# A change to a kernel

A Trainium2 kernel in raw Bass. Each change is traced through the code before it is run; then its result is given, and at the end why.

## The inputs

From the reference program:

~~~python
D_MODEL = 1024
BATCH = 1
SEQ = 512
DEPTH = 2
EPS_RMS = 1e-6
EPS_LN = 1e-5
W_CONV = D_MODEL
CONV_K = 31
W_POOL = D_MODEL
POOL_WINDOWS = (2, 4, 8, 16)
POOL_GROUPS = len(POOL_WINDOWS)
POOL_GW = W_POOL // POOL_GROUPS
W_EVEN_IN = 3 * W_CONV + 2 * W_POOL
W_EVEN_MIX = W_CONV + W_POOL
LRU_HEADS = 12
LRU_HD = 128
W_LRU = LRU_HEADS * LRU_HD
LRU_CONV_K = 4
LRU_C = 8.0
N_EVEN = (DEPTH + 1) // 2
N_ODD = DEPTH // 2
N_A_LAYERS = DEPTH // 2
N_B_LAYERS = DEPTH - N_A_LAYERS
SSM_GROUP = 16
SSM_GROUPS = D_MODEL // SSM_GROUP
SSM_STATE = 64
SSM_CHUNK = 128
DT_MIN = 1e-3
DT_MAX = 1e-1
HEAD_DIM = 64
N_HEADS = D_MODEL // HEAD_DIM
N_KV_HEADS = N_HEADS // 4
GQA_GROUP = N_HEADS // N_KV_HEADS
WINDOW = 128
ATTN_BLOCK = 128
ROPE_THETA = 500000.0
ROT_DIM = HEAD_DIM // 4
D_FF = 4 * D_MODEL
PLE_DIM = 256
RMS_EPS = 1e-6
NEG_INF = -1e30
_drawn_inputs = setup_inputs
def setup_inputs(seed=0):
    out = dict(first_inputs(seed))
    for name, value in second_inputs(seed + 1).items():
        if name != "x":
            out[name + "_2"] = value
    return out
def setup_inputs(seed=0):
    import zlib
    import numpy as np
    out = dict(_drawn_inputs(seed))
    spreads = {}
    factors = {'norm_even': 4.147,
     'conv_a_b': 8.0,
     'ln_a_g': 8.0,
     'ln_a_b': 8.0,
     'pool_b': 8.0,
     'norm_odd': 6.184,
     'b_rg': 8.0,
     'b_ig': 8.0,
     'norm_mix_2': 6.611,
     'ssm_lambda_re_2': 64.0,
     'ssm_log_dt_2': 2.714,
     'ssm_b_re_2': 3.684,
     'ssm_b_im_2': 3.704,
     'ssm_c_re_2': 3.753,
     'ssm_c_im_2': 3.718,
     'kv_norm_2': 8.0,
     'attn_sinks_2': 24.665,
     'norm_ple_2': 8.0,
     'norm_final_2': 7.99}
    for name, (base, spread) in spreads.items():
        noise = np.random.default_rng([zlib.crc32(name.encode()), seed]).standard_normal(out[name].shape)
        drawn = base * np.exp(spread * noise) if base else spread * noise
        out[name] = __import__('jax').numpy.asarray(drawn.astype(out[name].dtype))
    for name, factor in factors.items():
        out[name] = (out[name] * factor).astype(out[name].dtype)
    return out
~~~

## The kernel

This version passes the check below. Parts that the changes do not touch are left out, as marked.

~~~python
import itertools
import math
from collections import deque
from contextlib import ExitStack
import numpy as np
import concourse.bass as bass
from concourse import mybir
F32 = mybir.dt.float32
F32R = mybir.dt.float32r
ALU = mybir.AluOpType
ACT = mybir.ActivationFunctionType
AX = mybir.AxisListType
T = 512
# ... lines 14 to 31 left out
CC = {"ident": 0, "rot": 128, "mask": 256, "cnt": 512, "iota": 576}
# ... lines 33 to 60 left out
    out += [("wq", 0, n) for n in Q_AT.values()] + [("proj1", 0, h) for h in PJ_AT.values()]
    return out + [("wo", 0, n) for n in range(8)]
ORDER = ([EVEN_UNIT[k](c) for k, c in EVEN] + [ODD_UNIT[k](c) for k, c in ODD]
         + [("glu", 0, n + 8 * (1 - g)) for n in range(8) for g in range(2)]
         + [("proj0", 0, h) for h in range(2)] + mlp_units(0) + [("gate0", 0, n) for n in range(8)]
# ... lines 66 to 71 stand in the diff
        self.nc, self.ctx, self.known = nc, ctx, known
        self.handle, self.count, self.value = {}, {}, {}
    def sem(self, name):
        if name not in self.handle:
            self.handle[name] = self.ctx.enter_context(self.nc.semaphore(name))
            self.count[name] = 0
        return self.handle[name]
    def inc(self, name, key, by=1):
        s = self.sem(name)
        self.count[name] += by
        assert (name, key) not in self.value, (name, key)
        self.value[name, key] = self.count[name]
        return s, by
    def at(self, name, key):
        s = self.sem(name)
        assert self.known is None or (name, key) in self.known, (name, key)
        return s, self.known[name, key] if self.known else 1
class Banks:
    def __init__(self, aps):
        self.queue, self.bank = deque((ap, None) for ap in aps), {}
    def take(self, key, freed_by):
        ap, before = self.queue.popleft()
        self.queue.append((ap, (freed_by, key)))
        self.bank[key] = ap
# ... lines 96 to 105 stand in the diff
    def sb(name, shape, dt=F32, c=ctx):
        return c.enter_context(nc.sbuf_tensor(name, shape, dt))
    H = sb("H", [128, 8, T])
    RAW = sb("RAW", [128, NR, 1024])
    WH = sb("WH", [128, NS, 1024], F32R)
    WL = sb("WL", [128, NS, 1024], F32R)
    VE = sb("VE", [128, NV])
    CO = sb("CO", [128, NCC])
    MEAN = sb("MEAN", [128, 128])
# ... lines 115 to 117 left out
    SM = sb("SM", [128, 16])
    SP4 = sb("SP4", [128, 2, 12])
    SM2 = sb("SM2", [128, 25])
    G12 = sb("G12", [128, 2, 8])
# ... lines 122 to 125 left out
    P0h, P0l = sb("P0h", [128, 8, T], F32R), sb("P0l", [128, 8, T], F32R)
    ACC = sb("ACC", [128, T])
    psum = [ctx.enter_context(nc.psum_tensor(f"B{i}", [128, 512], F32)) for i in range(8)]
    banks = Banks(psum[:6])
# ... lines 130 to 158 left out
    CA = sb("CA", [128, 3, 2, 4, 5, 32], F32, scope)
    sb("gap0", [128, 256], F32, scope)
    U4 = sb("U4", [128, 4, 4, 128], F32, scope)
    BX = sb("BX", [128, 2, 32, 32], F32, scope)
    TT = sb("TT", [128, 3, 4, 128], F32, scope)
    RHO = [sb("RHO0", [128, 4, 128], F32, scope)]
    MT = sb("MT", [128, 2, 2, 4, 128], F32, scope)
    PX = sb("PX", [128, 8, 2, 4, 128], F32, scope)
# ... lines 167 to 173 left out
    KT = sb("KT", [128, 2, T], F32, scope)
    V = sb("V", [128, 4, 256], F32, scope)
# ... lines 176 to 182 left out
    Q = sb("Q", [128, 8, T], F32, sub)
# ... lines 184 to 191 left out
    def tmp(i):
        return TMP[:, i, 0:T]
    flat = TMP[:, :, :].rearrange("p a b -> p (a b)")
    DI = flat[0:32, 6 * 576:6 * 576 + 1024].rearrange("p (g h) -> p g h", h=32)
    def fetch(sp, i):
        if i >= NR:
            sp.wait_ge(*at("w_lo", i - NR))
        sp.dma_start(RAW[:, i % NR, :], D["w"][i, :, :]).then_inc(*inc(f"w_raw{i % NR}", i, 16))
    upto = {"hi": 0, "lo": 0}
    def highs(act, end):
        while upto["hi"] < min(end, len(ORDER)):
            high(act, upto["hi"])
            upto["hi"] += 1
    def lows(pool, end):
        while upto["lo"] < min(end, len(ORDER)):
            low(pool, upto["lo"])
            upto["lo"] += 1
    def high(act, i):
        act.wait_ge(*at(f"w_raw{i % NR}", i))
        if i >= NS:
            act.wait_ge(*at("unit", ORDER[i - NS]))
        act.activation(WH[:, i % NS, :], RAW[:, i % NR, :], ACT.Copy).then_inc(*inc("w_hi", i))
    def low(pool, i):
        pool.wait_ge(*at("w_hi", i))
        pool.tensor_tensor(WL[:, i % NS, :], RAW[:, i % NR, :], WH[:, i % NS, :].bitcast(F32),
                           ALU.subtract).then_inc(*inc("w_lo", i))
    def weights(i):
        return WH[:, i % NS, :], WL[:, i % NS, :]
    def mm3(pe, out, wh, wl, xh, xl, start, stop):
        pe.matmul(out, wh, xh, start=start, stop=False)
        pe.matmul(out, wl, xh, start=False, stop=False)
        return pe.matmul(out, wh, xl, start=False, stop=stop)
    def linear(pe, what, xh, xl, chunks, freed_by, ready=None, half=None):
        i = IDX[what]
        wh, wl = weights(i)
        b, before = banks.take(what, freed_by)
        pe.wait_ge(*at("w_lo", i))
        if before:
# ... lines 230 to 236 stand in the diff
                half()
        last.then_inc(*inc("unit", what))
    ACC2 = {"even": 5, "ln": 5}
    def acc2(k):
        return tmp(ACC2.get(k, 8))
    def square(act, k, c, src, fast=False):
        step = 2 if fast else 1
        dst = ACC[:, :] if c == 0 else acc2(k) if fast and c == 1 else tmp(c % 2)
        if fast and c % 2 and c > 3:
            act.wait_ge(*at("acc2", (k, c - 2)))
        elif not (fast and c % 2) and c - 2 >= step:
            act.wait_ge(*at("acc", (k, c - 2)))
        act.activation(dst, src, ACT.Square).then_inc(*inc("sq", (k, c)))
    def add_square(pool, k, c, fast=False):
# ... lines 251 to 254 left out
        if c > step:
            pool.wait_ge(*at("acc", (k, c - step)))
        pool.tensor_tensor(ACC[:, :], ACC[:, :], tmp(c % 2), ALU.add).then_inc(*inc("acc", (k, c)))
    def add_square2(dve, k, c):
# ... lines 259 to 261 left out
        dve.tensor_tensor(acc2(k), acc2(k), tmp(1), ALU.add).then_inc(*inc("acc2", (k, c)))
    def stat_sums(pe, k, fast=False):
        b, before = banks.take(("sums", k), "stat_ms")
        if before:
            pe.wait_ge(*at(*before))
        pe.wait_ge(*at("acc", (k, 6 if fast else 7)))
# ... lines 268 to 270 left out
        for j in range(4):
            for i, x in enumerate(sums):
                last = pe.matmul(b[:, j:j + 1], x[:, j * 128:j * 128 + 128], MEAN[:, 0:1],
                                 start=i == 0, stop=i == len(sums) - 1)
        last.then_inc(*inc("stat_sums", k))
    def stat_mean(dve, k, eps=1e-6):
        dve.wait_ge(*at("stat_sums", k))
        dve.tensor_scalar(SM[:, 4:8], banks.bank["sums", k][:, 0:4], eps, None, ALU.add).then_inc(
# ... lines 279 to 282 left out
    def stat_spread(pe, k):
        b, before = banks.take(("spread", k), "ln_n" if k == "ln" else "rs")
# ... lines 285 to 287 left out
        for j in range(4):
            last = pe.transpose(b[:, j * 128:j * 128 + 128], SM[:, 8 + j:9 + j].to_broadcast([128, 128]), ident)
        last.then_inc(*inc("stat_spread", k))
    NORMS = ["even", "ln", "odd", "final", "mix", "mlp0", "ple0", "att", "mlp1", "ple1", "out"]
    def rs(k):
        return RS[:, NORMS.index(k) % 2, :]
    def stat_copy(act, k):
        act.wait_ge(*at("stat_spread", k))
        act.activation(rs(k), banks.bank["spread", k][:, :], ACT.Copy).then_inc(*inc("rs", ("spread", k)))
    def scaled(dve, out, what, k):
        dve.wait_ge(*at("unit", what))
        dve.wait_ge(*at("rs", ("spread", k)))
# ... lines 300 to 302 left out
    def split_lo(dve, k, c, dst, src, hi):
        dve.wait_ge(*at("x_hi", (k, c)))
        dve.tensor_tensor(dst, src, hi.bitcast(F32), ALU.subtract).then_inc(*inc("x_lo", (k, c)))
    def split_lo_scaled(dve, k, c, dst, src, g, hi):
        dve.wait_ge(*at("x_hi", (k, c)))
        dve.scalar_tensor_tensor(dst, src, g, hi.bitcast(F32), ALU.mult, ALU.subtract).then_inc(*inc("x_lo", (k, c)))
    def add_to_h(dve, what, n, key, before=None):
        dve.wait_ge(*at("unit", what))
        if before:
            dve.wait_ge(*at("h", before))
        dve.tensor_tensor(H[:, n, :], H[:, n, :], banks.bank[what][:, :], ALU.add).then_inc(*inc("h", key))
    def even_what(n):
        return EVEN_UNIT[EVEN[n][0]](EVEN[n][1])
    def sp_start(sp):
        sp.dma_start(VE[:, :], D["vecs"]).then_inc(*inc("ld_vecs", 0, 16))
        fetch(sp, 0)
        for c in range(8):
            sp.dma_start(H[:, c, :], D["xT"][c]).then_inc(*inc(f"ld_h{c}", c, 16))
            if c in (1, 4):
                fetch(sp, 1 + c // 4)
        sp.dma_start(CO[:, :], D["consts"]).then_inc(*inc("ld_consts", 0, 16))
    def chunk(c):
        return UP[:, c, 30:]
    def pe_even(pe):
        for n, (kind, c) in enumerate(EVEN):
# ... lines 328 to 331 left out
            elif kind == "P":
                i = IDX[what]
                wh, wl = weights(i)
                pe.wait_ge(*at("w_lo", i))
                for g in range(2):
                    for j in range(2):
# ... lines 338 to 340 left out
                        for kc in range(2):
                            ws = slice(((g * 2 + kc) * 2 + j) * 128, ((g * 2 + kc) * 2 + j) * 128 + 128)
                            x = 4 * c + 2 * g + kc
                            pe.wait_ge(*at("d_lo", x))
                            last = mm3(pe, b[:, :], wh[:, ws], wl[:, ws], E2h[:, x, :], E2l[:, x, :], kc == 0, kc == 1)
                        if (g, j) == (1, 1):
                            last.then_inc(*inc("unit", what))
                        else:
                            last.then_inc(*inc("unit", ("yb", o)))
# ... lines 350 to 401 left out
        what = even_what(n)
# ... lines 403 to 439 left out
        for key, dst, g in outs:
# ... lines 441 to 479 left out
    def dve_even_follow(dve, n, s):
        kind, c = EVEN[n]
        what = even_what(n)
# ... lines 483 to 489 left out
            dve.tensor_tensor(chunk(c), banks.bank[what][:, :], tmp(2 + c % 2), ALU.mult).then_inc(*inc("evac_d", what))
# ... lines 491 to 514 left out
        elif kind == "K" and s == 0:
# ... lines 516 to 526 left out
            elif c == 6:
                dve.wait_ge(*at("stat_spread", "ln"))
                for i in range(10):
                    if i < 8:
                        dve.tensor_tensor(chunk(i), chunk(i), banks.bank["spread", "ln"][:, :], ALU.mult).then_inc(
                            *inc("ln_n", i if i < 7 else ("spread", "ln")))
                    if 1 <= i < 9:
# ... lines 534 to 536 left out
                        if i == 1:
                            dve.wait_ge(*at("unit", ("pool", 0, 1)))
# ... lines 539 to 575 left out
    def pool_even_follow(pool, n, s):
        kind, c = EVEN[n]
        what = even_what(n)
        if kind == "G" and s == 0:
# ... lines 580 to 583 left out
            pool.wait_ge(*at("rs", ("spread", "even")))
            pool.tensor_tensor(t, t, rs("even"), ALU.mult).then_inc(*inc("glu_sig", c))
        elif kind == "B" and s == 0:
            g = c // 2
            src = 4 + c % 2
            pool.wait_ge(*at("evac_d", what))
            pool.wait_ge(*at("win_zero", 0))
            for lv in range(g + 1):
                sh = 1 << lv
                last = lv == g
# ... lines 594 to 615 left out
    def odd_what(n):
        return ODD_UNIT[ODD[n][0]](ODD[n][1])
    def pe_odd(pe):
        for i in range(2):
            banks.add(CB[i], ("x_lo", ("ya", 6 + i)))
        for n, (kind, c) in enumerate(ODD):
            what = odd_what(n)
            i = IDX[what]
            wh, wl = weights(i)
            if kind in "XG":
                linear(pe, what, P0h, P0l, range(8), "evac_d", "odd" if n == 0 else None)
            elif kind == "O":
                linear(pe, what, Yh, Yl, range(8), "h", "y" if c == 0 else None)
            elif kind == "R":
                pe.wait_ge(*at("w_lo", i))
                for h in range(4 * c, 4 * c + 4):
                    pe.wait_ge(*at("x_lo", ("xc", h)))
                    for j, r in enumerate("ri"):
                        b, before = banks.take((r, h), "evac_a")
                        pe.wait_ge(*at(*before))
                        ws = slice((h % 4) * 256 + 128 * j, (h % 4) * 256 + 128 * j + 128)
                        last = mm3(pe, b[:, :], wh[:, ws], wl[:, ws], Yh[:, h, :], Yl[:, h, :], True, True)
                        last.then_inc(*inc("unit", what if (h % 4, j) == (3, 1) else (r, h)))
            else:
                pe.wait_ge(*at("w_lo", i))
                for j in range(2):
                    b, before = banks.take(("q4", 2 * c + j), "h")
                    pe.wait_ge(*at(*before))
                    for kc in range(4):
                        if n == len(ODD) - 4 and j == 0:
                            pe.wait_ge(*at("x_lo", ("y", 8 + kc)))
                        ws = slice((4 * j + kc) * 128, (4 * j + kc) * 128 + 128)
                        last = mm3(pe, b[:, :], wh[:, ws], wl[:, ws], Yh[:, 8 + kc, :], Yl[:, 8 + kc, :], kc == 0, kc == 3)
                    last.then_inc(*inc("unit", what if j else ("q4", 2 * c)))
# ... lines 650 to 652 left out
                stat_spread(pe, "odd")
    def unit_key_ri(r, h):
        return ("rgig", 0, h // 4) if (r, h % 4) == ("i", 3) else (r, h)
    def act_odd(act):
# ... lines 657 to 663 stand in the diff
        kind, c = ODD[n]
        what = odd_what(n)
        if kind == "X" and s == 0:
            if c == 1:
                stat_copy(act, "odd")
# ... lines 669 to 678 left out
        elif kind == "R" and s == 0:
            for h in range(4 * c, 4 * c + 4):
                act.wait_ge(*at("unit", unit_key_ri("r", h)))
                if h > 3:
                    act.wait_ge(*at("scan", h - 4))
                act.activation(GT[:, h % 4, :], banks.bank["r", h][:, :], ACT.Sigmoid,
                               bias=vec("b_rg", h)).then_inc(*inc("evac_a", ("r", h)))
                act.wait_ge(*at("unit", unit_key_ri("i", h)))
                if h > 7:
                    act.wait_ge(*at("x_lo", ("y", h - 8)))
                act.activation(IX[:, h % 8, :], banks.bank["i", h][:, :], ACT.Sigmoid,
                               bias=vec("b_ig", h)).then_inc(*inc("evac_a", ("i", h)))
        elif kind == "R" and s == 1:
            for h in range(4 * c, 4 * c + 4):
                act.wait_ge(*at("ix", h))
                act.wait_ge(*at("x_lo", ("xc", h)))
# ... lines 695 to 700 left out
        elif kind == "G" and s == 0:
            act.wait_ge(*at("evac_d", what))
            act.activation(tmp(4 + c % 2), tmp(2 + c % 2), ACT.Sigmoid).then_inc(*inc("g_sig", c))
# ... lines 704 to 710 left out
        elif kind == "Q" and s == 0:
            for i in (2 * c, 2 * c + 1):
                act.wait_ge(*at("h", ("q4", i)))
                if i > 1:
                    act.wait_ge(*at("acc", ("final", max(i - 2, 1))))
                    act.wait_ge(*at("acc2", ("final", i - 2)))
                act.activation(tmp(i % 2), H[:, i, :], ACT.Square).then_inc(*inc("sq", ("final", i)))
# ... lines 718 to 721 left out
    def xc_first(act, h):
        act.wait_ge(*at("evac_d", ("in_odd", 0, h)))
# ... lines 724 to 737 left out
        for _ in table:
            pass
    def dve_odd_follow(dve, n, s):
        kind, c = ODD[n]
        what = odd_what(n)
        if kind == "X" and s == 0:
            if c == 0:
                return
            if c == 1:
                stat_mean(dve, "odd")
                dve.wait_ge(*at("xp_zero", 0))
                scaled(dve, XP[:, 0, 3:], odd_what(0), "odd").then_inc(*inc("evac_d", odd_what(0)))
            scaled(dve, XP[:, c % 2, 3:], what, "odd").then_inc(*inc("evac_d", what))
# ... lines 751 to 780 left out
        elif kind == "G" and s == 0:
            scaled(dve, tmp(2 + c % 2), what, "odd").then_inc(*inc("evac_d", what))
        elif kind == "G" and s == 1:
# ... lines 784 to 786 left out
            dve.tensor_tensor(ix, ix, tmp(4 + c % 2), ALU.mult).then_inc(*inc("g_y", c))
# ... lines 788 to 797 left out
        elif kind == "Q" and s == 0:
            for i in (2 * c, 2 * c + 1):
                dve.wait_ge(*at("unit", what if i % 2 else ("q4", i)))
                dve.wait_ge(*at("h", ("out_odd", 0, i)))
                dve.tensor_tensor(H[:, i, :], H[:, i, :], banks.bank["q4", i][:, :], ALU.add).then_inc(*inc("h", ("q4", i)))
            if c > 0:
                for i in (2 * c - 2, 2 * c - 1):
                    weighted_square(dve, i)
            if c == 0:
                dve_zeros(dve)
# ... lines 808 to 822 stand in the diff
            stat_root(pool, "odd")
        elif kind == "R" and s == 0:
            for h in range(4 * c, 4 * c + 4):
                pool.wait_ge(*at("evac_a", ("i", h)))
                pool.wait_ge(*at("xc", h))
                ix = IX[:, h % 8, :]
                pool.tensor_tensor(ix, ix, XC[:, h % 7, :], ALU.mult).then_inc(*inc("ix", h))
        elif kind == "R" and s == 2:
            for h in range(4 * c, 4 * c + 4):
                pool.wait_ge(*at("lru_n", h))
                t = GT[:, h % 4, :]
                pool.tensor_scalar(t, t, -1.0, 1.0, ALU.mult, ALU.add).then_inc(*inc("lru_a", h))
        elif kind == "G" and s == 0:
            pool.wait_ge(*at("evac_d", what))
            pool.wait_ge(*at("scan", c))
            ix = IX[:, c % 8, :]
            pool.tensor_tensor(ix, tmp(2 + c % 2), ix, ALU.mult).then_inc(*inc("g_x", c))
        elif kind == "O" and s == 1:
            if c in PX_AT:
                in_products(pool, PX_AT[c])
        elif kind == "Q" and s == 0:
            for i in (2 * c, 2 * c + 1):
                if 0 < i < 7:
                    pool.wait_ge(*at("sq", ("final", i)))
                    if i > 1:
# ... lines 848 to 855 stand in the diff
        return SPT[:, SC[n]:SC[n] + 32]
    def v3(ap):
        return ap.rearrange("p (g h) -> p g h", h=16)
    def act_params(act, part):
# ... lines 860 to 871 left out
    def dve_params(dve):
        number = itertools.count(1)
        done = {"par": 0}
        def key(name):
            done["par"] = name or next(number)
# ... lines 877 to 927 left out
        for _ in range(12):
# ... lines 929 to 970 left out
        u0 = v3(tmp(8))
# ... lines 972 to 983 left out
    def dve_turns(dve, q):
        x, y = SIN[:, q, :, :], COS[:, q, :, :]
        if q == 0:
            dve.wait_ge(*at("unit", ("in_odd", 0, 23)))
            dve.wait_ge(*at("par", "bb"))
        turns = FT[:, 0, 4 * q:4 * q + 4].unsqueeze(2).to_broadcast([128, 4, 128])
        steps = CO[:, CC["iota"]:CC["iota"] + 128].unsqueeze(1).to_broadcast([128, 4, 128])
        dve.tensor_tensor(x, turns, steps, ALU.mult).then_inc(*inc("turns", (q, 0)))
# ... lines 992 to 1007 left out
    def act_px_zero(act, q):
        if q == 0:
            act.wait_ge(*at("scan", 11))
        elif q == 2:
            act.wait_ge(*at("x_lo", ("y", 11)))
# ... lines 1013 to 1015 left out
    def dve_zeros(dve):
        dve.wait_ge(*at("unit", ("out_odd", 0, 7)))
# ... lines 1018 to 1021 left out
    def act_b(act):
        act.wait_ge(*at("bx_zero", 0))
        act.wait_ge(*at("par", "bb"))
        for r in range(2):
            for par in range(2):
                ps = slice(64 * par, 64 * par + 64)
# ... lines 1028 to 1032 left out
    def in_products(pool, q):
# ... lines 1034 to 1044 left out
        if q > 3:
            pool.wait_ge(*at("ca", CA_BEFORE[q]))
        for i, (x, y) in enumerate(((0, 0), (1, 1), (0, 1), (1, 0))):
            pool.tensor_tensor(products(q)[i], pw(x), b_(y), ALU.mult).then_inc(*inc("in_prod", (q, i)))
    def in_sums(eng, q):
        t = products(q)
        eng.wait_ge(*at("px_zero", q))
        eng.wait_ge(*at("in_prod", (q, 3)))
        for r, op in ((0, ALU.subtract), (1, ALU.add)):
            for par in range(2):
                ps = slice(64 * par, 64 * par + 64)
# ... lines 1056 to 1062 stand in the diff
        a, b, c = (SPT[:, o + 320 * i:o + 320 * i + 320].rearrange("p (g m h) -> p g m h", g=4, m=5) for i in range(3))
        def product(out, n, r, i):
            x = v3(SPT[:, SC[n]:SC[n] + 512])[:, 4 * q:4 * q + 4, :].unsqueeze(2).to_broadcast([128, 4, 5, 16])
            y = PW[:, r, :, 4 * q:4 * q + 4].rearrange("p m g -> p g m").unsqueeze(3).to_broadcast([128, 4, 5, 16])
            pool.tensor_tensor(out, x, y, ALU.mult).then_inc(*inc("ca_prod", (q, i)))
        def total(r, x, y, op, i):
            pool.wait_ge(*at("ca_prod", (q, i)))
            for par in range(2):
                ps = slice(64 * par, 64 * par + 64)
                pool.tensor_tensor(CA[ps, z, r, :, :, 16 * par:16 * par + 16], x[ps], y[ps], op).then_inc(
                    *(inc("ca", q) if r and par else inc("ca_part", (q, r, par))))
        if q:
            pool.wait_ge(*at("ca", q - 1))
        else:
            pool.wait_ge(*at("par", "bb"))
        for p in (4, 5, 6, 7):
# ... lines 1079 to 1091 stand in the diff
    def weighted_square(dve, c):
        dve.wait_ge(*at("sq", ("final", c)))
        if c == 0:
            dve.wait_ge(*at("par", "bb"))
            dve.tensor_scalar(tmp(8), tmp(0), G12[:, 1, 0:1], None, ALU.mult).then_inc(*inc("acc2", ("final", 0)))
        else:
            dve.wait_ge(*at("acc2", ("final", c - 1)))
            dve.scalar_tensor_tensor(tmp(8), tmp(c % 2), G12[:, 1, c:c + 1], tmp(8), ALU.mult, ALU.add).then_inc(
                *inc("acc2", ("final", c)))
    def pe_norms(pe):
        b, before = banks.take(("sums", "final"), "stat_ms")
        pe.wait_ge(*at(*before))
        pe.wait_ge(*at("acc", ("final", 6)))
        pe.wait_ge(*at("acc2", ("final", 6)))
        for j in range(4):
            ts = slice(128 * j, 128 * j + 128)
            pe.matmul(b[:, 2 * j:2 * j + 1], ACC[:, ts], MG[:, 0:1], start=j == 0, stop=False)
            pe.matmul(b[:, 2 * j + 1:2 * j + 2], tmp(8)[:, ts], MG[:, 0:1], start=False, stop=False)
        pe.wait_ge(*at("sq", ("final", 7)))
# ... lines 1111 to 1117 stand in the diff
            last = pe.transpose(b[:, j * 128:j * 128 + 128], SM2[:, 20 + j:21 + j].to_broadcast([128, 128]), ident)
        last.then_inc(*inc("stat_spread", "mix"))
        b, before = banks.take(("spread", "final"), "rs")
        pe.wait_ge(*at(*before))
        for j in range(4):
            last = pe.transpose(b[:, j * 128:j * 128 + 128], SM2[:, 16 + j:17 + j].to_broadcast([128, 128]), ident)
        last.then_inc(*inc("stat_spread", "final"))
    def dve_norms(dve):
        b = banks.bank["sums", "final"]
        dve.wait_ge(*at("stat_sums", "final"))
        dve.tensor_scalar(SM2[:, 8:12], b[:, 0:8:2], 1e-6, None, ALU.add).then_inc(*inc("first_ms", 0))
        dve.wait_ge(*at("first_ms", 0))
        dve.scalar_tensor_tensor(SM2[:, 12:16], SM2[:, 8:12], 1e-6, b[:, 1:8:2], ALU.mult, ALU.add).then_inc(
            *inc("stat_ms", ("sums", "final")))
    def pool_norms(pool):
# ... lines 1133 to 1158 stand in the diff
            for pr in (1, 3):
                o, x = copy_u4(j, pr)
# ... lines 1161 to 1167 stand in the diff
                sp.wait_ge(*at("y_mm", q - 4))
            for j in range(4):
                src = D["u"][q].rearrange("(a h) j c -> j h a c", a=4)[j]
                sp.dma_start(U4[32 * j:32 * j + 32, q % 4, :, :], src).then_inc(
                    *inc(f"u4_in{q % 4}", q if j == 3 else (q, j), 16))
    def pe_transposes(pe, q):
        pe.wait_ge(*at("px", q))
        for r in range(2):
            b, before = banks.take(("mt", q, r), "mt")
            pe.wait_ge(*at(*before))
            for g in range(4):
                last = pe.transpose(b[:, g * 128:g * 128 + 128], PX[:, q, r, g, :], ident)
            last.then_inc(*inc("px_t", (q, r)))
    def act_transposes(act, q):
        if q > 1:
            act.wait_ge(*at("v_mm", (q - 2, 1)))
        for r in range(2):
            act.wait_ge(*at("px_t", (q, r)))
            act.activation(MT[:, q % 2, r, :, :].rearrange("p a b -> p (a b)"), banks.bank["mt", q, r][:, :],
                           ACT.Copy).then_inc(*inc("mt", ("mt", q, r)))
    def pe_toeplitz(pe, q):
        z = q % 3
        b, before = banks.take(("tt", q), "tt_copy")
# ... lines 1191 to 1194 left out
        for g in range(4):
            for r in range(2):
                last = pe.matmul(b[0:32, 128 * g:128 * g + 128], BX[:, r, 4 * q + g, :],
                                 CA[:, z, r, g, 0:4, :].rearrange("p m h -> p (m h)"), start=r == 0, stop=r == 1)
        last.then_inc(*inc("tt_mm", q))
    def diagonal(dve, q):
        k0 = four(banks.bank["tt", q][0:32, :])[:, :, 0:32]
        dve.wait_ge(*at("tt_mm", q))
        if q == 0:
            dve.wait_ge(*at("direct", 0))
        dve.tensor_tensor(k0, k0, DI[:, 4 * q:4 * q + 4, :], ALU.add).then_inc(*inc("tt_d", q))
    def act_toeplitz(act, q):
# ... lines 1207 to 1211 left out
        bv = four(banks.bank["tt", q][0:32, :])
        for j in range(4):
            act.activation(TT[32 * j:32 * j + 32, z, :, 32 * j:128], bv[:, :, 0:128 - 32 * j], ACT.Copy).then_inc(
                *inc("tt_copy", ("tt", q) if j == 3 else (q, j)))
    def pe_v(pe, q):
        for r in range(2):
            b, before = vbanks.take(("v", q, r), "state")
# ... lines 1219 to 1225 stand in the diff
            for g in range(4):
                last = pe.matmul(b[:, 128 * g:128 * g + 128], MT[:, q % 2, r, g, :], U4[:, q % 4, g, :], start=True, stop=True)
            last.then_inc(*inc("v_mm", (q, r)))
    def act_decay(act, q):
        if q > 1:
            act.wait_ge(*at("scan_z", (q - 2, 1)))
        elif q == 0:
            act.wait_ge(*at("x_lo", ("y", 11)))
        z = RHO[q % 2][:, :, :]
        act.activation(z, FT[:, 1, 4 * q:4 * q + 4].unsqueeze(2).to_broadcast([128, 4, 128]), ACT.Copy).then_inc(
            *inc("decay_all", q))
        act.wait_ge(*at("decay_all", q))
        act.activation(z[:, :, 0:1], z[:, :, 0:1], ACT.Copy, scale=0.0).then_inc(*inc("decay", q))
    def dve_turn_in(dve, q):
        c, s = (t[:, q, :, :].rearrange("p g c -> p (g c)") for t in (COS, SIN))
        vr, vi = (banks.bank["v", q, r][:, :] for r in range(2))
        t0, t1 = tmp(2), tmp(3)
# ... lines 1243 to 1259 left out
    def dve_scan(dve, q):
        rho = RHO[q % 2][:, :, :].rearrange("p g c -> p (g c)")
        dve.wait_ge(*at("decay", q))
        for r in range(2):
            v = banks.bank["v", q, r][:, :]
            dve.wait_ge(*at("turn_in", (q, 4 + r)))
            dve.tensor_tensor_scan(v, rho, v, 0.0, ALU.mult, ALU.add).then_inc(*inc("scan_z", (q, r)))
    def dve_turn_out(dve, q):
        c, s = (t[:, q, :, :].rearrange("p g c -> p (g c)") for t in (COS, SIN))
        zr, zi = (banks.bank["v", q, r][:, :] for r in range(2))
        t0, t1 = tmp(2), tmp(3)
# ... lines 1271 to 1284 left out
        elif q == 0:
            dve.wait_ge(*at("x_lo", ("y", 11)))
        dve.tensor_tensor(xr, zr, t1, ALU.subtract).then_inc(*inc("state", ("v", q, 0)))
        dve.wait_ge(*at("turn_out", (q, 3)))
# ... lines 1289 to 1295 stand in the diff
        for g in range(4):
            pe.matmul(b[:, 128 * g:128 * g + 128], TT[:, z, g, :], U4[:, q % 4, g, :], start=True, stop=False)
            for r in range(2):
                last = pe.matmul(b[:, 128 * g + 1:128 * g + 128], CA[:, z, r, g, 1:5, :].rearrange("p m h -> p (m h)"),
                                 X[:, q % 2, r, g, 0:127], start=False, stop=r == 1)
        last.then_inc(*inc("y_mm", q))
    def g_buf(q):
        return tmp(4 + q % 2)
    def act_y(act, q):
        act.wait_ge(*at("y_mm", q))
        if q > 1:
            act.wait_ge(*at("g_lo", ("g", q - 2)))
        b = banks.bank["y", q]
        for i in range(4):
            for pr in range(4):
                o, x = g_buf(q)[32 * pr:32 * pr + 32, i:T:4], b[32 * i:32 * i + 32, 128 * pr:128 * pr + 128]
                act.activation(o, x, ACT.Gelu_apprx_tanh).then_inc(
                    *inc("y_gelu", ("y", q) if (i, pr) == (3, 3) else (q, i, pr)))
        act.wait_ge(*at("y_gelu", ("y", q)))
        split_hi(act, "g", q, P0h[:, q, :], g_buf(q))
    def pool_y(pool, q):
# ... lines 1317 to 1362 stand in the diff
        dve_u4(dve)
        dve_u(dve, 1)
        diagonal(dve, 0)
        for q in range(8):
# ... lines 1367 to 1381 stand in the diff
                if CA_BEFORE[p] == q:
                    in_products(pool, p)
# ... lines 1384 to 1392 stand in the diff
                gate = ("glu", 0, 8 + n)
                highs(act, IDX[gate] + 4)
                act.wait_ge(*at("unit", gate))
                if n > 1:
                    act.wait_ge(*at("h", ("glu", n - 2)))
                act.activation(tmp(2 + n % 2), banks.bank[gate][:, :], ACT.Sigmoid).then_inc(*inc("evac_a", gate))
                highs(act, IDX[gate] + 5)
            if n > 0:
                norm_in_act(act, "mlp0", n - 1, [("mlp0", P1h, vec("norm_mlp", n - 1))], ("glu", n - 1))
    def dve_glu(dve):
        for n in range(9):
            if n < 8:
                value = ("glu", 0, n)
                s = tmp(2 + n % 2)
                if n == 0:
                    dve.wait_ge(*at("rs", ("spread", "final")))
                    dve.wait_ge(*at("ssm_u", 7))
                dve.scalar_tensor_tensor(H[:, n, :], H[:, n, :], vec("final_norm", n), rs("final"), ALU.mult,
                                         ALU.mult).then_inc(*inc("h", ("final", n)))
                dve.wait_ge(*at("unit", value))
                dve.wait_ge(*at("evac_a", ("glu", 0, 8 + n)))
                dve.tensor_tensor(s, s, banks.bank[value][:, :], ALU.mult).then_inc(*inc("evac_d", value))
                dve.wait_ge(*at("evac_d", value))
                dve.wait_ge(*at("h", ("final", n)))
                dve.tensor_tensor(H[:, n, :], H[:, n, :], s, ALU.add).then_inc(*inc("h", ("glu", n)))
            if n > 0:
                split_lo_scaled(dve, "mlp0", n - 1, P1l[:, n - 1, :], H[:, n - 1, :], vec("norm_mlp", n - 1),
# ... lines 1420 to 1438 left out
    def pe_proj(pe, l, h):
        what = (f"proj{l}", 0, h)
        wh, wl = weights(IDX[what])
        xh, xl = p_split(l, 0)
        pe.wait_ge(*at("w_lo", IDX[what]))
        for n in range(4):
# ... lines 1445 to 1447 left out
            for kc in range(2):
                if h == 0 and n == 0:
                    pe.wait_ge(*at("x_lo", (("p", l), kc)))
                ws = slice((n * 2 + kc) * 128, (n * 2 + kc) * 128 + 128)
                last = mm3(pe, b[:, :], wh[:, ws], wl[:, ws], xh[:, kc, :], xl[:, kc, :], kc == 0, kc == 1)
            last.then_inc(*inc("unit", what if n == 3 else ("pj", l, c)))
    def act_proj(act, l, h):
        for n in range(4):
            c = 4 * h + n
            act.wait_ge(*at("unit", (f"proj{l}", 0, h) if n == 3 else ("pj", l, c)))
            act.activation(PJ[:, c, :], banks.bank["pj", l, c][:, :], ACT.Copy).then_inc(*inc("evac_a", ("pj", l, c)))
# ... lines 1459 to 1494 left out
    def act_hidden(act, l, q, c):
        s = mlp_tmp(q, c)
        act.wait_ge(*at("evac_d", (f"up{l}", 0, 8 * q + c)))
        act.activation(mlp_split(l, q)[0][:, c, :], s, ACT.Square)
        act.activation(s, s, ACT.Square).then_inc(*inc("x_hi", ((f"hidden{l}", q), c)))
    def dve_hidden(dve, l, q, c):
        what = (f"up{l}", 0, 8 * q + c)
        dve.wait_ge(*at("unit", what))
        dve.wait_ge(*at("rs", ("spread", f"mlp{l}")))
        dve.scalar_tensor_tensor(mlp_tmp(q, c), banks.bank[what][:, :], 0.0, rs(f"mlp{l}"), ALU.max,
                                 ALU.mult).then_inc(*inc("evac_d", what))
# ... lines 1506 to 1607 left out
        what = rope_what(key)
# ... lines 1609 to 1614 left out
        b, before = banks.take(("rot", key), "rope_m")
# ... lines 1616 to 1633 left out
    def pe_values(pe, hf):
        what = ("wv", 0, hf)
        wh, wl = weights(IDX[what])
        pe.wait_ge(*at("w_lo", IDX[what]))
        for tb in range(4):
            if hf == 0:
                _, before = banks.take(("v", tb), "evac_a")
                pe.wait_ge(*at(*before))
            o = banks.bank["v", tb][:, 0:256]
            for kc in range(4):
                c = 4 * hf + kc
                ts, ws = slice(128 * tb, 128 * tb + 128), slice(256 * kc, 256 * kc + 256)
                pe.matmul(o, P2h[:, c, ts], wh[:, ws], start=c == 0, stop=False)
                pe.matmul(o, P2h[:, c, ts], wl[:, ws], start=False, stop=False)
                last = pe.matmul(o, P2l[:, c, ts], wh[:, ws], start=False, stop=c == 7)
# ... lines 1649 to 1661 left out
    def pe_scores(pe, n):
        kv, blk, k0, nk, p_ = place(n)
        ks = slice(128 * blk - 128 + k0, 128 * blk + 128)
        for hp in range(2):
# ... lines 1666 to 1668 left out
            for j in range(2):
                c = 4 * (kv // 2) + 2 * hp + j
                last = pe.matmul(b[:, 256 * j:256 * j + nk], Q[p_, c, 128 * blk:128 * blk + 128], KT[p_, kv // 2, ks],
# ... lines 1672 to 1723 left out
    def pe_weights(pe, n):
        for hf in halves(n):
            b, before = banks.take(("wt", n, hf), "evac_a")
            pe.wait_ge(*at(*before))
            for h in range(4):
# ... lines 1729 to 1731 left out
                last = pe.transpose(b[:, 128 * h:128 * h + 128], s_head(n, h)[:, o:o + 128], ident)
# ... lines 1733 to 1739 left out
    def pe_out(pe, n):
        kv, blk, k0, nk, p_ = place(n)
        b, before = banks.take(("o", n), "x_lo")
# ... lines 1743 to 1745 left out
        for i, hf in enumerate(halves(n)):
            pe.wait_ge(*at("evac_a", ("wt", n, hf)))
            last = pe.matmul(b[p_, :], V[:, blk - 1 + hf, 64 * kv:64 * kv + 64], wt_buf(n, hf), start=i == 0,
# ... lines 1749 to 1884 left out
    def dve_end(dve):
        stat_mean(dve, "out")
        dve.wait_ge(*at("rs", ("spread", "out")))
# ... lines 1888 to 1933 left out
    def gpsimd(pool):
# ... lines 1935 to 1938 left out
        lows(pool, IDX[("proj0", 0, 1)] + 4)
# ... lines 1940 to 1945 left out
    def sync(sp):
        sp_start(sp)
        for i in range(NR, len(ORDER)):
            fetch(sp, i)
# ... lines 1950 to 1957 stand in the diff
                    sp.dma_start(p_buf(0, kc), D["pT"][0][:, kc, :]).then_inc(*inc(f"ld_p{kc}", 0, 16))
                sp.wait_ge(*at("unit", ("glu", 0, 8)))
                sp.dma_start(RO[:, :, :], D["rope"]).then_inc(*inc("ld_rope", 0, 16))
            elif i == IDX[("wq", 0, 7)] + 5:
                sp.wait_ge(*at("rope", ("q", 7)))
                for kc in range(2):
                    sp.dma_start(p_buf(1, kc), D["pT"][1][:, kc, :]).then_inc(*inc(f"ld_p{kc}", 1, 16))
        for c in range(8):
            sp.wait_ge(*at("out", c))
            sp.dma_start(D["out"][c], tmp(c)).then_inc(*inc("st_out", c, 16))
        sp.wait_ge(*at("st_out", 7))
# ... lines 1969 to 1975 left out
def matrices(x):
# ... lines 1977 to 1979 left out
    return {
        "in_even": x["w_in_even"][0], "out_even": x["w_out_even"][0], "pool": x["pool_w"][0],
        "in_odd": x["w_in_odd"][0], "out_odd": x["w_out_odd"][0], "rgig": rg,
        "glu": x["ssm_w_glu_2"][0], "up0": x["w_up_2"][0], "down0": x["w_down_2"][0],
# ... lines 1984 to 2002 left out
    for i, what in enumerate(order):
# ... lines 2004 to 2020 left out
    def add(v, n):
        cols.append(np.asarray(v).reshape(n, 128).T)
# ... lines 2023 to 2101 left out
~~~

## The check

Each version is built for the chip and then run in the instruction-level simulator with its race detector on. The run must end, and the outputs must be finite and agree with the reference within bounds. A version can fail by a data race, a semaphore race, a deadlock, NaN or inf, wrong values, a read of memory that it has not written, or a refusal by the build. The simulator fills memory that was never written with NaN and refuses most reads of bytes that still belong to an earlier tile.

## Change 1, to the kernel above

~~~diff
--- before.py
+++ after.py
@@ -66,6 +66,7 @@
          + att_units() + mlp_units(1) + [("gate1", 0, n) for n in range(8)])
 IDX = {what: i for i, what in enumerate(ORDER)}
 assert len(IDX) == len(ORDER) == 281
+GLU0 = IDX["glu", 0, 8]
 NR = NS = 3
 class Signals:
     def __init__(self, nc, ctx, known):
@@ -96,10 +97,6 @@
         return ap, before
     def add(self, ap, before):
         self.queue.append((ap, before))
-    def hold(self, key):
-        ap, before = self.queue.popleft()
-        self.bank[key] = ap
-        return ap, before
 def program(nc, ctx, known, D):
     m = Signals(nc, ctx, known)
     inc, at = m.inc, m.at
@@ -230,7 +227,7 @@
             pe.wait_ge(*at(*before))
         for n, c in enumerate(chunks):
             if ready:
-                pe.wait_ge(*at("g_lo" if ready == "g" else "x_lo", (ready, c)))
+                pe.wait_ge(*at("x_lo", (ready, c)))
             ws = slice(n * 128, n * 128 + 128)
             last = mm3(pe, b[:, :], wh[:, ws], wl[:, ws], xh[:, c, :], xl[:, c, :], n == 0, n == len(chunks) - 1)
             if half and n == 3:
@@ -657,7 +654,7 @@
         for n in range(len(ODD) + 3):
             for s in (3, 2, 1, 0):
                 if s == 0 and n < len(ODD):
-                    highs(act, IDX[odd_what(n)] + 4)
+                    highs(act, min(IDX[odd_what(n)] + 4, GLU0))
                 if 0 <= n - s < len(ODD):
                     act_odd_follow(act, n - s, s)
     def act_odd_follow(act, n, s):
@@ -808,15 +805,18 @@
             elif c == 3:
                 weighted_square(dve, 6)
     def pool_odd(pool):
+        first = tables(pool, 0)
         pool.wait_ge(*at("unit", ("out_even", 0, 7)))
         pool.memset(XP[:, :, 0:3], 0.0).then_inc(*inc("xp_zero", 0))
         for n in range(len(ODD) + 3):
             for s in (3, 2, 1, 0):
                 if s == 0 and n < len(ODD):
-                    lows(pool, IDX[odd_what(n)] + 4)
+                    lows(pool, min(IDX[odd_what(n)] + 4, GLU0))
                 if 0 <= n - s < len(ODD):
-                    pool_odd_follow(pool, n - s, s)
-    def pool_odd_follow(pool, n, s):
+                    pool_odd_follow(pool, n - s, s, first)
+        for _ in first:
+            pass
+    def pool_odd_follow(pool, n, s, first):
         kind, c = ODD[n]
         what = odd_what(n)
         if kind == "X" and c == 0 and s == 0:
@@ -848,8 +848,8 @@
                         pool.wait_ge(*at("acc", ("final", i - 1)))
                     pool.tensor_tensor(ACC[:, :], tmp(0) if i == 1 else ACC[:, :], tmp(i % 2), ALU.add).then_inc(
                         *inc("acc", ("final", i)))
-            if c == 1:
-                tables(pool, 0)
+                    if i > 2:
+                        next(first, None)
     def sw(i):
         return SW[:, i, :]
     def spc(n):
@@ -1056,7 +1056,7 @@
                 o = PX[ps, q, r, :, :].rearrange("p g (j w h) -> p g j w h", j=4, w=2)[:, :, :, par, :]
                 eng.tensor_tensor(o, t[2 * r][ps], t[2 * r + 1][ps], op).then_inc(
                     *(inc("px", q) if r and par else inc("px_part", (q, r, par))))
-    CA_BEFORE = {4: 2, 5: 2, 6: 3, 7: 4}
+    CA_BEFORE = {4: 2, 5: 3, 6: 4, 7: 5}
     def tables(pool, q):
         z = q % 3
         o = SC["br"]
@@ -1079,13 +1079,19 @@
             if CA_BEFORE[p] == q - 1:
                 pool.wait_ge(*at("px", p))
         product(a, "cr", 0, 0)
+        yield
         product(b, "ci", 1, 1)
+        yield
         product(c, "cr", 1, 2)
+        yield
         pool.wait_ge(*at("ca_zero", z))
         if q > 2:
             pool.wait_ge(*at("y_mm", q - 3))
+        elif q == 0:
+            pool.wait_ge(*at("acc", ("final", 6)))
         total(0, a, b, ALU.subtract, 2)
         pool.wait_ge(*at("ca_part", (q, 0, 1)))
+        yield
         product(a, "ci", 0, 3)
         total(1, c, a, ALU.add, 3)
         pool.wait_ge(*at("ca", q))
@@ -1111,7 +1117,7 @@
         for j in range(4):
             last = pe.matmul(b[:, 2 * j:2 * j + 2], tmp(1)[:, 128 * j:128 * j + 128], MG[:, 0:2], start=False, stop=j == 3)
         last.then_inc(*inc("stat_sums", "final"))
-        b, before = banks.hold(("spread", "mix"))
+        b, before = banks.take(("spread", "mix"), "ssm_mix")
         pe.wait_ge(*at(*before))
         pe.wait_ge(*at("stat_root", "final"))
         for j in range(4):
@@ -1133,26 +1139,28 @@
         pool.wait_ge(*at("stat_ms", ("sums", "final")))
         pool.tensor_tensor(SM2[:, 16:24], SM2[:, 8:16], SM2[:, 0:8], ALU.pow).then_inc(*inc("stat_root", "final"))
     def u_buf(q):
-        return tmp(q % 2).rearrange("p (j c) -> p j c", j=4)
+        u = tmp(q % 2) if q else banks.bank["u0"][:, :]
+        return u.rearrange("p (j c) -> p j c", j=4)
     def dve_u(dve, q):
         if q == 0:
             dve.wait_ge(*at("stat_spread", "mix"))
-        elif q == 2:
-            dve.wait_ge(*at("u4_d", 0))
-            dve.wait_ge(*at("u4_a", 0))
+            dve.wait_ge(*at(*u0_before[0]))
+        elif q == 1:
+            dve.wait_ge(*at("rs", ("spread", "mix")))
         elif q > 2:
             dve.wait_ge(*at(f"u_out{q % 2}", q - 2))
         def steps(ap):
-            return ap.rearrange("p (c j) -> p j c", j=4)
-        dve.scalar_tensor_tensor(u_buf(q), steps(H[:, q, :]), G12[:, 0, q:q + 1], steps(banks.bank["spread", "mix"][:, :]),
-                                 ALU.mult, ALU.mult).then_inc(*inc("ssm_u", q))
+            return ap.rearrange("p (c j) -> p c j", j=4)
+        root = rs("mix") if q > 1 else banks.bank["spread", "mix"][:, :]
+        dve.scalar_tensor_tensor(u_buf(q).rearrange("p j c -> p c j"), steps(H[:, q, :]), G12[:, 0, q:q + 1], steps(root),
+                                 ALU.mult, ALU.mult).then_inc(*(inc("ssm_mix", ("spread", "mix")) if q == 1 else inc("ssm_u", q)))
     def copy_u4(j, pr):
         return U4[32 * j:32 * j + 32, 0, pr, :], u_buf(0)[32 * pr:32 * pr + 32, j, :]
     def dve_u4(dve):
         dve.wait_ge(*at("ssm_u", 0))
         for j in range(4):
             for pr in (0, 2):
-                dve.tensor_copy(*copy_u4(j, pr)).then_inc(*(inc("u4_d", 0) if (j, pr) == (3, 2) else inc("u4_d", (j, pr))))
+                dve.tensor_copy(*copy_u4(j, pr)).then_inc(*(inc("u4_d", "u0") if (j, pr) == (3, 2) else inc("u4_d", (j, pr))))
     def act_u4(act):
         act.wait_ge(*at("ssm_u", 0))
         for j in range(4):
@@ -1161,7 +1169,7 @@
                 act.activation(o, x, ACT.Copy).then_inc(*(inc("u4_a", 0) if (j, pr) == (3, 3) else inc("u4_a", (j, pr))))
     def sp_u(sp):
         for q in range(1, 8):
-            sp.wait_ge(*at("ssm_u", q))
+            sp.wait_ge(*(at("ssm_u", q) if q > 1 else at("ssm_mix", ("spread", "mix"))))
             sp.dma_start(D["u"][q], u_buf(q)).then_inc(*inc(f"u_out{q % 2}", q, 16))
             sp.wait_ge(*at(f"u_out{q % 2}", q))
             if q > 3:
@@ -1219,7 +1227,7 @@
             pe.wait_ge(*at(*before))
             pe.wait_ge(*at("mt", ("mt", q, r)))
             if r == 0 and q == 0:
-                pe.wait_ge(*at("u4_d", 0))
+                pe.wait_ge(*at("u4_d", "u0"))
                 pe.wait_ge(*at("u4_a", 0))
             elif r == 0:
                 pe.wait_ge(*at(f"u4_in{q % 4}", q))
@@ -1289,7 +1297,7 @@
         dve.scalar_tensor_tensor(xi, zi, -1.0, t0, ALU.mult, ALU.subtract).then_inc(*inc("state", ("v", q, 1)))
     def pe_y(pe, q):
         z = q % 3
-        b, before = banks.take(("y", q), "y_gelu")
+        b, before = ybanks.take(("y", q), "y_gelu")
         pe.wait_ge(*at(*before))
         pe.wait_ge(*at("tt_copy", ("tt", q)))
         pe.wait_ge(*at("state", ("v", q, 1)))
@@ -1317,46 +1325,56 @@
         pool.wait_ge(*at("x_hi", ("g", q)))
         pool.tensor_tensor(P0l[:, q, :], g_buf(q), P0h[:, q, :].bitcast(F32), ALU.subtract).then_inc(*inc("g_lo", ("g", q)))
     ODD_END = ("out_odd4", 0, 3)
-    vbanks = Banks([])
-    vbanks.bank = banks.bank
+    vbanks, ybanks, u0_before = Banks([]), Banks([]), []
+    vbanks.bank = ybanks.bank = banks.bank
     def pe_ssm(pe):
         for _ in range(4):
             vbanks.queue.append(banks.queue.pop())
         pe_transposes(pe, 0)
         pe_transposes(pe, 1)
         pe_norms(pe)
+        b, before = banks.take("u0", "u4_d")
+        u0_before.append(before)
         pe_toeplitz(pe, 0)
         pe_v(pe, 0)
-        pe_v(pe, 1)
         pe_toeplitz(pe, 1)
         pe_transposes(pe, 2)
+        pe_v(pe, 1)
+        for _ in range(2):
+            ybanks.queue.append(banks.queue.popleft())
         for q in range(8):
-            pe_y(pe, q)
-            if q == 5:
-                banks.add(banks.bank["spread", "mix"], ("ssm_u", 7))
             if q + 2 < 8:
-                pe_v(pe, q + 2)
                 pe_toeplitz(pe, q + 2)
             if q + 3 < 8:
                 pe_transposes(pe, q + 3)
-        banks.queue.extend(vbanks.queue)
+            if q == 7:
+                banks.queue.extend(vbanks.queue)
+                pe_glu_start(pe, range(5))
+            pe_y(pe, q)
+            if q + 2 < 8:
+                pe_v(pe, q + 2)
+        pe_glu_start(pe, range(5, 7))
+        banks.queue.extend(ybanks.queue)
     def act_ssm(act):
         act_transposes(act, 0)
         act_transposes(act, 1)
         act_decay(act, 0)
+        act_decay(act, 1)
         act_u4(act)
+        stat_copy(act, "mix")
         stat_copy(act, "final")
         act_toeplitz(act, 0)
-        act_decay(act, 1)
         act_transposes(act, 2)
         act_toeplitz(act, 1)
+        highs(act, GLU0 + 3)
         for q in range(8):
-            act_y(act, q)
             if q + 2 < 8:
                 act_toeplitz(act, q + 2)
-                act_decay(act, q + 2)
             if q + 3 < 8:
                 act_transposes(act, q + 3)
+            if q + 2 < 8:
+                act_decay(act, q + 2)
+            act_y(act, q)
     def dve_ssm(dve):
         dve_norms(dve)
         dve_u(dve, 0)
@@ -1367,15 +1385,20 @@
             dve_turn_in(dve, q)
             if q + 2 < 8:
                 dve_u(dve, q + 2)
+            if q == 0:
+                diagonal(dve, 1)
             dve_scan(dve, q)
             dve_turn_out(dve, q)
-            if q < 7:
-                diagonal(dve, q + 1)
+            if q + 2 < 8:
+                diagonal(dve, q + 2)
     def pool_ssm(pool):
         pool_norms(pool)
         for q in range(1, 11):
             if q < 8:
-                tables(pool, q)
+                for _ in tables(pool, q):
+                    pass
+            if q == 2:
+                lows(pool, GLU0 + 3)
             if q > 2:
                 pool_y(pool, q - 3)
             for p in (4, 5, 6, 7):
@@ -1384,9 +1407,25 @@
                     in_sums(pool, p)
                     pool.wait_ge(*at("px", p))
     GLU = [("glu", 0, n + 8 * (1 - g)) for n in range(8) for g in range(2)]
+    def pe_glu_start(pe, chunks):
+        for what in GLU[:3]:
+            i = IDX[what]
+            wh, wl = weights(i)
+            if chunks[0] == 0:
+                _, before = banks.take(what, "evac_a" if what[2] > 7 else "evac_d")
+                pe.wait_ge(*at(*before))
+                pe.wait_ge(*at("w_lo", i))
+            b = banks.bank[what]
+            for c in chunks:
+                pe.wait_ge(*at("g_lo", ("g", c)))
+                ws = slice(128 * c, 128 * c + 128)
+                last = mm3(pe, b[:, :], wh[:, ws], wl[:, ws], P0h[:, c, :], P0l[:, c, :], c == 0, c == 7)
+            if chunks[-1] == 7:
+                last.then_inc(*inc("unit", what))
     def pe_glu(pe):
-        for what in GLU:
-            linear(pe, what, P0h, P0l, range(8), "evac_a" if what[2] > 7 else "evac_d", "g" if what == GLU[0] else None)
+        pe_glu_start(pe, range(7, 8))
+        for what in GLU[3:]:
+            linear(pe, what, P0h, P0l, range(8), "evac_a" if what[2] > 7 else "evac_d")
     def act_glu(act):
         for n in range(9):
             if n < 8:
@@ -1950,8 +1989,9 @@
             if i == IDX[("out_even", 1, 7)] + 6:
                 sp.wait_ge(*at("unit", ("out_even", 1, 7)))
                 sp.dma_start(SPT[:, :], D["ssm"]).then_inc(*inc("ld_ssm", 0, 16))
-            elif i == IDX[("glu", 0, 8)] + 5:
+            elif i == GLU0 + 2:
                 sp_u(sp)
+            elif i == GLU0 + 5:
                 for z in range(2):
                     sp.wait_ge(*at("g_lo", ("g", 6 + z)))
                 for kc in range(2):
~~~

### Trace

**Step 1, the hunks in order.**
- `GLU0` names the index of ("glu",0,8).
- `Banks.hold` goes. `linear` loses its `"g"` case.
- `highs`/`lows` in the odd phase are capped at GLU0.
- `tables` becomes a generator. Trip 0 advances by `next(first, None)` for i > 2 and is drained after the loop.
- `CA_BEFORE` becomes 2,3,4,5.
- `tables` gains yields and a wait on acc (final,6).
- The spread bank for "mix" is taken with `"ssm_mix"`.
- `u_buf(0)` moves to PSUM bank "u0". `dve_u` gets new waits, views and the source `rs("mix")`. Keys "u4_d","u0" and "ssm_mix" are new.
- `sp_u`, `pe_v` and `pe_y` (now `ybanks`) follow.
- `pe_ssm`, `act_ssm`, `dve_ssm` and `pool_ssm` are reordered.
- `pe_glu_start` opens three GLU groups early. `sp_u` moves from GLU0+5 to GLU0+2.

**Step 2, the generator.** Q trips visit i = 2c, 2c+1, and the `next` sits inside `0 < i < 7`, so i = 3,4,5,6 call it. i=3 waits par "bb" and issues product a; i=4 gives b; i=5 gives c. i=6 waits `ca_zero` and acc (final,6), issued just before on the same queue, then total 0 and ca_part. The drain issues product 3 and total 1. Scratch `a` is rewritten only after `pool.wait_ge(*at("ca_part", (q, 0, 1)))`. Later trips are exhausted by a `for`, so no instruction is lost.

**Step 3, weight slots.** ORDER puts the odd units directly before GLU, so the last odd unit is GLU0-1 and both caps reach GLU0. `fetch(GLU0+2)` waits w_lo(GLU0-1), which pool_odd issues. `highs(act, GLU0 + 3)` needs w_raw up to GLU0+2 and units GLU0-3..GLU0-1, all finished in the odd phase. The matching `lows` run in pool trip 2. SP then enters `sp_u`, whose latest PE need is y_mm(3), and no weight after GLU0+2 is needed before that. There is no cycle here.

**Step 4, banks before the loop.** Eight banks exist: six plus two CB. Four are popped to vbanks, leaving A,B,C,D. Transposes 0 take A,B; transposes 1 take C,D. Sums take A, mix B, final C, u0 D with before = mt(1,1), and `dve.wait_ge(*at(*u0_before[0]))` waits for that. Toeplitz 0 takes A, freed by stat_ms. Toeplitz 1 takes B, freed by ssm_mix. Transposes 2 take C (freed by rs final) and D (freed by u4_d "u0").

Does ssm_mix cover ScalarE's read of B? `dve_u(1)` waits rs mix before it increments ssm_mix, so it does. Does u4_d cover ScalarE's read of D? Not by itself. But `pe_v(0)` waits u4_a 0 and stands earlier on the PE queue than transposes 2, and that wait holds back later instructions.

**Step 5, collisions on B and D.** `dve_u(0)` reads B and writes D. ScalarE reads D only after ssm_u 0, and `stat_copy(act,"mix")` follows `act_u4`, so it starts after `dve_u(0)`. `dve_u(1)` reads B after the copy has finished. On D, VectorE copies pr 0,2 (partitions 0-31, 64-95) while ScalarE copies pr 1,3 (32-63, 96-127). The same bank is read by two engines at once. The Trainium skill's PSUM page says collisions go by bank and 32-partition quadrant, and different quadrants run clean. The quadrants are disjoint.

**Step 6, operands of dve_u.** in0 is H in SBUF. in1 is the PSUM spread (q 0,1) or SBUF rs. The scalar is SBUF. That is one PSUM tensor input at most, and the PSUM output is fp32. Output view `p c j` is [128,128,4] with steps 1 and 128, and it matches `steps(ap)`. Element (c,j) goes to j*128+c, the same values as before.

**Step 7, tmp and RS.** `dve_u(2)` has no wait now and writes tmp(0). Its last square was final 6, read by pool and VectorE. PE waited acc 6 and acc2 6 before stat_sums, and VectorE waited stat_sums. `dve_u(1)` writes tmp(1) after rs mix, hence after PE's read for stat_sums. u_buf(3) waits u_out1 of 1, and u_buf(4) waits u_out0 of 2. `rs("mix")` is slot 0 (index 4), final slot 1, mlp0 slot 1. Slot 0 last held odd, whose readers are ahead of the Q units.

**Step 8, the loop's banks.** ybanks get A (tt_copy 0) and B (tt_copy 1), leaving C,D. q=0: tt2 C, mt3 D,C. q=1: tt3 D, mt4 C,D. q=4: tt6 C, mt7 D,C. q=5: tt7 D. At q=7 the queue is C (mt 7,1), D (tt_copy 7), then v(6,0), v(6,1), v(7,0), v(7,1). GLU takes C, D and the v(6,0) bank, while y(7) uses ybanks. Each open group owns a whole bank, so no `start` clears another's bits. Chunks 0-4, 5-6 and 7 give one start and one stop.

**Step 9, deadlock.** PE trip 0: toeplitz 2 needs mt(2,0) and ca 2. Transposes 3 need tt_copy 2, hence diagonal 2, placed after VectorE's turn_out(0), which needs v(0). That was issued already. ScalarE's toeplitz 1 precedes the loop and needs diagonal 1, placed after turn_in(0).

Middle trip q=3: toeplitz 5 needs ca 5; pool trip 5 follows px 6 in trip 4 and needs y_mm(2). Transposes 6 need px 6, whose pool trip needs y_mm(1) and act_y(1). Transposes 7 at q=4 need px 7 in pool trip 5, behind act_y(2).

At q=7 g_lo 0..4 needs act_y(4) and pool trip 7, which waits y_mm(4). g_lo 5,6 is asked only after y(7). Nothing points back.

**Step 10, px order.** `in_products(p)` for p=4,5,6,7 now runs in pool trips 2,3,4,5, each after tables(q) with its matching `ca` wait, and the next `tables` waits px p. The scratch address is in left-out lines.

**Step 11, act_decay(1) moved.** It now runs before `act_u4` and before the final copy. Trip 1 carries no wait of its own before its first write. RHO[1]'s address is left out, as only RHO0 is printed. ScalarE has by then waited x_lo (y,11) in decay(0) and px_t(1,1), but not stat_sums. If RHO[1] lay on a buffer that the norms still read, this would race; no printed line says so. This remains open.

**Step 12, handover to GLU.** `pe_glu` finishes chunk 7 after g_lo 7 and increments three units in order. `linear` on GLU[3] waits w_lo(GLU0+3), whose high waits unit GLU[0]. P0 is then complete, so dropping the `"g"` waits is sound. `vbanks` and `ybanks` both return, making eight banks. `at("ssm_u", 1)` and `at("u4_d", 0)` have no printed user left.

**Step 13, weighing.** No printed line yields a fault. The riskiest new access is bank D as u0, closed by `u0_before` for its write and by `pe.wait_ge(*at("u4_a", 0))` ahead of transposes 2 for its reuse. The residual doubt is the earlier `act_decay(1)` write to an address not shown, which would be a data race. The forecast is a pass.

Verdict before the run: it passes the check (chance of passing: 70 in 100).

### Result

The version passed the check. It also gave the right result on a Trainium2 chip.

## Why change 1 passed

A near version failed with a data race:

~~~text
RaceCondition: Serialization hazard (Pool instruction with Q7 core 4 reading SBUF partitions 64-79 then Pool instruction with Q7 core 0 reading SBUF partitions 64-79): the earlier instruction is Pool instruction #241 and engine Pool is only synchronized with Pool instructions through #240 when the current instruction issues; two Q7 cores both reading, or both writing, the same 16 SBUF partitions at the same time can corrupt data and hang the Pool engine (seen on trn2 hardware). Make the Pool engine wait for the earlier instruction's completion before it issues the current one.
Earlier instruction:
[cut]
~~~

From that version to this one:

~~~diff
--- before.py
+++ after.py
@@ -1088,4 +1088,6 @@
         if q > 2:
             pool.wait_ge(*at("y_mm", q - 3))
+        elif q == 0:
+            pool.wait_ge(*at("acc", ("final", 6)))
         total(0, a, b, ALU.subtract, 2)
         pool.wait_ge(*at("ca_part", (q, 0, 1)))
@@ -1143,5 +1145,5 @@
         if q == 0:
             dve.wait_ge(*at("stat_spread", "mix"))
-            dve.wait_ge(*at("u0_free", 0))
+            dve.wait_ge(*at(*u0_before[0]))
         elif q == 1:
             dve.wait_ge(*at("rs", ("spread", "mix")))
@@ -1324,5 +1326,5 @@
         pool.tensor_tensor(P0l[:, q, :], g_buf(q), P0h[:, q, :].bitcast(F32), ALU.subtract).then_inc(*inc("g_lo", ("g", q)))
     ODD_END = ("out_odd4", 0, 3)
-    vbanks, ybanks = Banks([]), Banks([])
+    vbanks, ybanks, u0_before = Banks([]), Banks([]), []
     vbanks.bank = ybanks.bank = banks.bank
     def pe_ssm(pe):
@@ -1333,6 +1335,5 @@
         pe_norms(pe)
         b, before = banks.take("u0", "u4_d")
-        pe.wait_ge(*at(*before))
-        pe.sem_inc(*inc("u0_free", 0))
+        u0_before.append(before)
         pe_toeplitz(pe, 0)
         pe_v(pe, 0)
~~~

The tightest place is the fourth `next(first, None)`, at i = 6. Just before it, Pool issues the 128-partition ACC add for ("final", 6). Then `total(0, ...)` runs on `ps = slice(64 * par, 64 * par + 64)`. The message gives the rule: two Q7 cores both reading, or both writing, the same 16 SBUF partitions at once is a hazard, even with different bytes. Cores count from the operand's start partition. Core 4 of the full add reads partitions 64-79, and core 0 of the `par` = 1 half reads them too.

`total` waits `ca_prod` (q, 2), the product issued at i = 5, which is older than the add. `pool.wait_ge(*at("acc", ("final", 6)))` makes Pool wait for the add itself.

The near version lacks that line. Its message has Pool synchronized through #240 with #241 outstanding. Likely #240 is product c, #241 the add, and the current instruction the `par` = 1 half. The message's printed part does not name them.

Before the change, `tables(pool, 0)` ran whole after the adds of `c == 1`. The wait on product c then covered every earlier Pool instruction. For q > 0, product c again comes last before `total`.

The `u0_before` edits do not touch this pair; neither was run separately.

The trace in hindsight. Nothing in the trace names the hazard that the near version hit. Step 2 comes nearest: it counts the four advances correctly and sees the add wait, "issued just before on the same queue", but treats it as harmless and never asks what it orders. No Q7 core map is applied to the 64-partition halves. Step 13 ranks bank D as the riskiest access, while the near version shows a tighter place in the generator. Recounted, the bank rotation (C, D free at q = 7), RS slots, `CA_BEFORE` trips and `y_mm` waits agree with the code. Steps 10 and 11 rest on left-out addresses. The pass settles the doubt over the earlier `act_decay(1)` for the simulator's detector; the chip run only gave the right result.

To carry over. When Pool work is interleaved with other Pool work, check each instruction starting at partition 64 against the immediately preceding full-height Pool instruction: a wait on an older producer does not cover one issued in between, even when the two share no bytes.
